# A change to a kernel

A Trainium2 kernel in raw Bass. Each change is traced through the code before it is run; then its result is given, and at the end why.

## The inputs

From the reference program:

~~~python
D_MODEL = 2048
BATCH = 1
SEQ = 256
DEPTH = 1
MIX_WIDTH = D_MODEL
RWKV_WIDTH = MIX_WIDTH // 2
CONV_WIDTH = MIX_WIDTH - RWKV_WIDTH
HEAD_DIM = 64
RWKV_HEADS = RWKV_WIDTH // HEAD_DIM
CONV_GROUPS = CONV_WIDTH // HEAD_DIM
CONV_K = 3
DECAY_LORA = max(32, int(round(1.8 * RWKV_WIDTH ** 0.5 / 32)) * 32)
AAA_LORA = max(32, int(round(1.8 * RWKV_WIDTH ** 0.5 / 32)) * 32)
GATE_LORA = max(32, int(round(0.6 * RWKV_WIDTH ** 0.8 / 32)) * 32)
RWKV_COLS = 3 * RWKV_WIDTH + DECAY_LORA + AAA_LORA + GATE_LORA
CONV_COLS = 3 * CONV_WIDTH
IN_COLS = RWKV_COLS + CONV_COLS
NORM_EPS = 1e-6
GN_EPS = 64e-5
PEER_HEADS = 8
N_KEYS = 128
N_EXPERTS = N_KEYS * N_KEYS
PEER_QUERY_DIM = 256
PEER_HALF = PEER_QUERY_DIM // 2
PEER_TOPK = 16
PEER_TOKEN_BLOCK = 128
kernel_name = 'hybrid_rwkv7_shortconv_peer_layer'
_drawn_inputs = setup_inputs
def setup_inputs(seed: int = 0) -> dict:
    key = jax.random.key(seed)
    ks = jax.random.split(key, 32)
    L, D = DEPTH, D_MODEL
    nrm = lambda k, shape, std: jax.random.normal(k, shape, jnp.float32) * std
    return {
        'x': nrm(ks[0], (BATCH, SEQ, D), 1.0),
        'c': nrm(ks[1], (BATCH, D), 1.0),
        'ada_w': nrm(ks[2], (L, D, 6 * D), 0.5 * D ** -0.5),
        'ada_b': nrm(ks[3], (L, 6 * D), 0.01),
        'pre_mix_w': 1.0 + nrm(ks[4], (L, D), 0.02),
        'post_mix_w': 1.0 + nrm(ks[5], (L, D), 0.02),
        'w_in': nrm(ks[6], (L, D, IN_COLS), D ** -0.5),
        'rwkv_mix': jax.random.uniform(ks[7], (L, RWKV_COLS), jnp.float32),
        'w0': -1.0 + nrm(ks[8], (L, RWKV_WIDTH), 0.5),
        'w_up': nrm(ks[9], (L, DECAY_LORA, RWKV_WIDTH), 0.1),
        'a0': nrm(ks[10], (L, RWKV_WIDTH), 0.1),
        'a_up': nrm(ks[11], (L, AAA_LORA, RWKV_WIDTH), 0.5 * AAA_LORA ** -0.5),
        'g_up': nrm(ks[12], (L, GATE_LORA, RWKV_WIDTH), GATE_LORA ** -0.5),
        'k_k': 0.85 + nrm(ks[13], (L, RWKV_WIDTH), 0.05),
        'k_a': 1.0 + nrm(ks[14], (L, RWKV_WIDTH), 0.05),
        'r_k': nrm(ks[15], (L, RWKV_HEADS, HEAD_DIM), 0.1),
        'ln_x_w': 1.0 + nrm(ks[16], (L, RWKV_WIDTH), 0.02),
        'ln_x_b': nrm(ks[17], (L, RWKV_WIDTH), 0.01),
        'conv_w': nrm(ks[18], (L, CONV_K, CONV_WIDTH), CONV_K ** -0.5),
        'conv_norm_w': 1.0 + nrm(ks[19], (L, CONV_WIDTH), 0.02),
        'w_out': nrm(ks[20], (L, MIX_WIDTH, D), MIX_WIDTH ** -0.5),
        'pre_ffn_w': 1.0 + nrm(ks[21], (L, D), 0.02),
        'post_ffn_w': 1.0 + nrm(ks[22], (L, D), 0.02),
        'w_q': nrm(ks[23], (L, D, PEER_HEADS * PEER_QUERY_DIM), D ** -0.5),
        'sub_keys_1': nrm(ks[24], (L, PEER_HEADS, N_KEYS, PEER_HALF), PEER_HALF ** -0.5),
        'sub_keys_2': nrm(ks[25], (L, PEER_HEADS, N_KEYS, PEER_HALF), PEER_HALF ** -0.5),
        'expert_u': nrm(ks[26], (L, N_EXPERTS, D), D ** -0.5),
        'expert_v': nrm(ks[27], (L, N_EXPERTS, D), (PEER_HEADS * PEER_TOPK) ** -0.5),
    }
def setup_inputs(seed=0):
    import zlib
    import numpy as np
    out = dict(_drawn_inputs(seed))
    spreads = {}
    factors = {'k_k': 2.943, 'ln_x_w': 3.373, 'ln_x_b': 5.758, 'post_ffn_w': 8.0}
    for name, (base, spread) in spreads.items():
        noise = np.random.default_rng([zlib.crc32(name.encode()), seed]).standard_normal(out[name].shape)
        drawn = base * np.exp(spread * noise) if base else spread * noise
        out[name] = __import__('jax').numpy.asarray(drawn.astype(out[name].dtype))
    for name, factor in factors.items():
        out[name] = (out[name] * factor).astype(out[name].dtype)
    return out
~~~

## The kernel

This version passes the check below. Parts that the changes do not touch are left out, as marked.

~~~python
from contextlib import ExitStack
import math
import numpy as np
import concourse.bass as bass
from concourse import mybir
ALU = mybir.AluOpType
ACT = mybir.ActivationFunctionType
AX = mybir.AxisListType
F32 = mybir.dt.float32
I32 = mybir.dt.int32
U32 = mybir.dt.uint32
BF16 = mybir.dt.bfloat16
P = 128
D = 2048
T = 256
TB = T // P
KC = D // P
VECS = 6
VEC_ORDER = (1, 0, 2, 3, 4, 5)
SL = 2048
RING = 8
GROUP = 512
KT = 4
TILES = KC // KT
ZS = T + 1
R, K, V, B, C, X_ = range(6)
WSLOTS = 6
LORA = 3
PAIRS = 8
# ... lines 30 to 32 left out
NCH = T // CH
LEVELS = 6
DECAY = math.exp(-0.5)
HEADS, TOPK, NKEYS = 8, 16, 128
KTOP = HEADS * TOPK
# ... lines 38 to 43 left out
C_PMW, C_PFW, C_PG1, C_PG2, C_AB, C_C, C_ML, C_PP = 0, 16, 32, 48, 64, 160, 176, 180
NCOL = C_PP + PAIRS * PC
ACT_K = [k for k in range(KC) if k // 2 % 2 == 0]
VEC_K = [k for k in range(KC) if k // 2 % 2 == 1]
ACT_H = " ".join(f"h{k}" for k in ACT_K)
VEC_H = " ".join(f"h{k}" for k in VEC_K)
OUT_K = tuple(k for k in range(KC) if k % PAIRS != PAIRS - 1) + (PAIRS - 1, KC - 1)
OUT_BANKS = ((6, 7), (0, 1), (2, 3), (0, 1))
class Steps:
    def __init__(self, sem, names, lead=False):
        self.sem, self.names, self.per = sem, names.split(), len(names.split())
        assert len(set(self.names)) == self.per
        self.lead = self.per if lead else 0
        self.next = 0
    def at(self, name, i=0):
        return i * self.per + (self.lead + self.names.index(name) + 1)
    def done(self, ins, name):
        assert self.names[self.next % self.per] == name, (self.names[self.next % self.per], name)
        self.next += 1
        return ins.then_inc(self.sem, 1)
def build_layer(nc, x, cols, ada, w_in, w_tail, lora_up, keys,
                u_dense, u_rows, v_dense, v_rows, out):
    with ExitStack() as ctx:
# ... lines 67 to 75 left out
        def view(a, *shape):
            n = int(np.prod(shape))
            v = arena[:, a:a + n]
            if len(shape) == 2:
                v = v.rearrange("p (a b) -> p a b", a=shape[0])
            if len(shape) == 3:
                v = v.rearrange("p (a b c) -> p a b c", a=shape[0], b=shape[1])
            return v
        def new(*shape):
            return view(take(int(np.prod(shape))), *shape)
        def sem(name):
            return ctx.enter_context(nc.semaphore(name))
        def bank(b, lo=0, hi=512):
            return ps[:, b * 512 + lo:b * 512 + hi]
# ... lines 90 to 95 left out
        colp = new(NCOL)
        ident, ones = new(P), new(P)
# ... lines 98 to 100 left out
        m0T, strict, incl = new(P), new(P), new(CH)
        cst = new(4)
        silu_c, tmp16 = new(KC), new(KC)
        modc = new(VECS, KC)
# ... lines 105 to 110 stand in the diff
        yT_at = take(0)
        yT = new(KC, T)
        z_at = take(0)
        z = new(6, ZS)
        tz, sgz = new(T), new(2, T)
        kv = view(z_at, KC, P)
        acc_at = take(0)
        acc = new(D)
        g_at = take(0)
        xn = new(TB, D)
# ... lines 121 to 143 left out
        X, XT, T1 = new(NCH, P), new(NCH, P), new(NCH, P)
# ... lines 145 to 151 left out
        xs = new(TB, D)
        mixrow = new(TB, D)
        gw1 = new(D)
        junk_at = take(0)
        junk = new(D)
# ... lines 157 to 164 left out
        dense = view(dense_at, TB, NKEYS, P)
# ... lines 166 to 174 left out
        eq = new(2 * TOPK, TOPK)
        topv, pos, hi_u, lo_u, hi_f, lo_f = (new(2, TOPK) for _ in range(6))
        iota, minus_p = new(P), new(1)
# ... lines 178 to 180 left out
        idx2T = new(T)
        ident_h = new(P // 2).bitcast(BF16)
        idx1_h = [new(KTOP // 2).bitcast(BF16) for _ in range(TB)]
        actv, wv = new(TB, KTOP), new(TB, KTOP)
        assert take(0) <= ring_at + 3 * SL
        row_at = take(0)
        u_row = [new(GU) for _ in range(UROWS)]
        tile_at += [take(KU * P), take(KU * P)]
        assert take(0) <= dense_at, (take(0), dense_at)
        u_tile = [view(a, KU, P) for a in tile_at]
        gate, idx1f, idx2f = (view(front_at + n * TB * KTOP, TB, KTOP) for n in range(3))
        val1T, wT = (view(front_at + (3 + n) * TB * KTOP, T) for n in range(2))
# ... lines 193 to 200 stand in the diff
        land = [sem(f"slot_landed{s}") for s in range(RING)]
        early_land = [sem(f"early_landed{s}") for s in range(ADA_SLOTS - 2)]
        w_used, ada_used = sem("weight_tile_used"), sem("ada_tile_used")
        x_in, cols_in, keys_in, lw_in = sem("x_in"), sem("cols_in"), sem("keys_in"), sem("lora_up_in")
# ... lines 205 to 209 left out
        v0 = Steps(sem("vec_prologue"), "den rec silu " + " ".join(before_small(0)) + " xn0 xn1 " + " ".join(
            " ".join([n for n in group_sums(g) if n not in before_small(g)] +
                     (before_small(g + 1) if g + 1 < EG else []) + [f"m{g} s{g} n{g}"]) for g in range(EG)) +
            " zero dl0 dl1 dl2 ml0 ml1 ml2 res1 reset sg")
        a0 = Steps(sem("act_prologue"), "expc sq0 sq1 ln exp " + " ".join(f"e{k}" for k in range(0, KC, 2)) + " " +
                   " ".join(f"h{k}" for k in range(KC)) + " tanh za tg")
        p0 = Steps(sem("pe_prologue"), "w0 " + " ".join(f"tr{k}" for k in range(0, KC, 2)) + " " +
                   " ".join(f"c{g - 1} w{g}" for g in range(1, EG)) + f" c{EG - 1}")
        vm = Steps(sem("vec_mixing"), "akt rk rbk bon " + " ".join(f"XT{m} c{m - 1}" for m in (1, 2, 3)) +
                   " XT4 XT5 qp2 et g s2 s3 yc yn aff addb yg cout")
        am = Steps(sem("act_mixing"), "lt vtok atok btok ktok X0 T1_1 u1 X1 T1_2 X2 T1_3 X3 T1_4 X4 T1_5 qp1 f0 f1 f2 lnc rsc y lny rsy")
        pm = Steps(sem("pe_mixing"), "lt akt vtr atr btr ktr Xt0 u1 bon " + " ".join(f"T1_{m} X{m}" + (f" Xt{m}" if m < LEVELS - 1 else "") for m in range(1, LEVELS)) +
                   " qp g_ et conv f s2 s3 y mean var")
        gm = Steps(sem("pool_mixing"), "XT0a XT0 m1 u m2 m3 m4 m5 cyb csq sqy")
        vn = Steps(sem("vec_next"), "pp npp zr zk zv kkr den sig cs cse kk kka t1 kf ab0 ab1 bb0 bb1 rk")
        an = Steps(sem("act_next"), "ew ea gT vb0 vb1 Wt Wi We lnk rn")
        pn = Steps(sem("pe_next"), "wa g kks", lead=True)
        gn = Steps(sem("pool_next"), "dr dk dv kk2 kb0 kb1 rt")
        mod_sum, mod_out = sem("modulation_turned"), sem("modulation_columns")
# ... lines 229 to 238 stand in the diff
        vr = sem("vec_routing")
        gates, picked = sem("gate_scores_ready"), sem("experts_picked")
        ar = sem("act_routing")
        numbers = sem("numbers_made")
# ... lines 243 to 252 left out
        turned, turn_out = sem("one_hot_turned"), sem("turned_one_hot_evacuated")
        wT_ps, wT_out = sem("weights_turned"), sem("turned_weights_evacuated")
        pool_w, vec_w = sem("weighted_one_hot_by_pool"), sem("weighted_one_hot_by_vec")
        token_ps, token_out = sem("token_weights_ready"), sem("token_weights_evacuated")
        v_land = [sem(f"v_row_landed{s}") for s in range(len(v_row))]
# ... lines 258 to 277 left out
        def _(sp):
            for q in range(2 * KC):
# ... lines 280 to 282 left out
                sp.dma_start(dst, ada[q]).then_inc(landed, 16)
# ... lines 284 to 287 left out
            for q in range(2):
                early_free(sp, 2 * KC - 2 + q)
                sp.dma_start(ring[:, WSLOTS + q, :], ada[2 * KC + q]).then_inc(land[WSLOTS + q], 16)
            sp.wait_ge(p0.sem, p0.at("tr14"))
            sp.dma_start(lw.rearrange("p a b -> p (a b)"), lora_up[0]).then_inc(lw_in, 16)
            for t in range(3):
                m = WSLOTS + t
                sp.wait_ge(w_used, m - WSLOTS + 1)
                sp.dma_start(ring[:, m % WSLOTS, :], w_in[m]).then_inc(land[m % WSLOTS], 16)
            def round_loads(i, last):
                if not last:
                    sp.wait_ge(pn.sem, pn.at("g", i))
                    sp.dma_start(lw.rearrange("p a b -> p (a b)"), tile_of(lora_up, i + 1)).then_inc(lw_in, 16)
                for t in range(8):
                    if t < 6 and not last:
                        sp.wait_ge(w_used, i * 6 + (LORA + 6 + t - WSLOTS + 1))
                        s = (LORA + t) % WSLOTS
                        sp.dma_start(ring[:, s, :], tile_of(w_in, i * 6 + (LORA + 6 + t))).then_inc(land[s], 16)
                    if last and t < 6:
                        sp.wait_ge(w_used, LORA + 6 * PAIRS - WSLOTS + t + 1)
                        s = (LORA + t) % WSLOTS
                        sp.dma_start(ring[:, s, :], w_tail[t]).then_inc(land[s], 16)
                    if t < 6 or not last:
                        sp.wait_ge(ada_used, i * 8 + (2 + t - 1))
                        s = WSLOTS + t % 2
                        sp.dma_start(ring[:, s, :], tile_of(ada, i * 8 + (2 * KC + 2 + t))).then_inc(land[s], 16)
# ... lines 314 to 318 left out
            for e in (vm, am, pm, gm):
                sp.wait_ge(e.sem, PAIRS * e.per)
            sp.dma_start(xs[:, :, :], x.rearrange("(b p) n -> p b n", p=P)).then_inc(x_in, 16)
            sp.dma_start(kv.rearrange("p a b -> p (a b)"), keys).then_inc(keys_in, 16)
            for n in range(6, 22):
                m = LORA + 6 * PAIRS + n
                sp.wait_ge(w_used, m - WSLOTS + 1)
                sp.dma_start(ring[:, m % WSLOTS, :], w_tail[n]).then_inc(land[m % WSLOTS], 16)
            def query_tile(q):
                sp.dma_start(q_slot[q % len(q_slot)], w_tail[22 + q]).then_inc(q_land[q % len(q_slot)], 16)
            def product_tile(j):
                sp.dma_start(u_tile[j % len(u_tile)].rearrange("p a b -> p (a b)"), u_dense[j]).then_inc(tile_land[j % len(u_tile)], 16)
            sp.wait_ge(w_used, WOUT + 16)
            sp.wait_ge(ada_used, NADA)
            sp.wait_ge(m_out, 8)
# ... lines 334 to 340 stand in the diff
                query_tile(q)
                if 5 <= q < 9:
                    product_tile(q - 5)
            for j in range(4, NKEYS):
                sp.wait_ge(tile_ps, j - 3)
                product_tile(j)
            for j in range(NKEYS, 2 * NKEYS):
                sp.wait_ge(tile_ps, j - 3)
                sp.dma_start(u_tile[j % len(u_tile)].rearrange("p a b -> p (a b)"), v_dense[j - NKEYS]).then_inc(tile_land[j % len(u_tile)], 16)
                if j - 4 == NKEYS + (TB + 1) * D // P:
                    sp.wait_ge(stored, 16)
                    sp.dma_start(xf[:, :, :], rows_of(out)).then_inc(x_in, 16)
            for tb in range(TB):
                for h, c in enumerate(OUT_COLS):
                    sp.wait_ge(fin_v, 2 * tb + h + 1)
                    sp.dma_start(out[tb * P:(tb + 1) * P, c], xf[:, tb, c]).then_inc(stored, 16)
            sp.wait_ge(stored, 16 * (2 * TB + 1))
        @block.gpsimd
        def _(pool):
# ... lines 360 to 460 left out
                    out=row, out_offset=None, in_=table[:, :],
                    in_offset=bass.IndirectOffsetOnAxis(ap=i32(idx[:, b, k:k + 1]), axis=0)).then_inc(landed, 16)
            pool.wait_ge(w_used, WOUT + 16 + 2)
            nc.gpsimd.iota(iota, [[1, P]], base=0, channel_multiplier=0, allow_small_or_imprecise_dtypes=True).then_inc(numbers, 1)
# ... lines 465 to 478 stand in the diff
                    pool.wait_ge(picked, n // (2 * TOPK) + 1)
                if n >= UROWS:
                    pool.wait_ge(u_dot, n - UROWS + 1)
                gather(u_row[n % UROWS], u_rows, b, k, u_land[n % UROWS])
                if n >= WEIGH_AT:
                    weigh(n - WEIGH_AT)
            for n in range(TB * KTOP):
                b, k = divmod(n, KTOP)
                if n == 0:
                    pool.wait_ge(tile_ps, NKEYS)
                elif n < len(v_row):
                    pool.wait_ge(u_dot, TB * KTOP - UROWS + n)
# ... lines 491 to 498 stand in the diff
        def _(act):
            act.dma_start(colp, cols).then_inc(cols_in, 16)
            act.dma_start(xn[:, :, :], x.rearrange("(b p) n -> p b n", p=P)).then_inc(x_in, 16)
            act.wait_ge(cols_in, 16)
            a0.done(nc.scalar.activation(tmp16, colp[:, C_C:C_C + KC], ACT.Exp, scale=-1.0), "expc")
            act.wait_ge(x_in, 16)
            for b in range(TB):
                a0.done(nc.scalar.activation(ring_junk(b), xn[:, b, :], ACT.Square, accum_out=ss[:, b:b + 1]), f"sq{b}")
            act.wait_ge(consts, NCONST)
            act.wait_ge(a0.sem, a0.at("sq1"))
            a0.done(nc.scalar.activation(lns[:, 0:2], ss[:, 0:2], ACT.Ln, bias=cst[:, 0:1], scale=1.0 / D), "ln")
            act.wait_ge(a0.sem, a0.at("ln"))
            a0.done(nc.scalar.activation(rstd[:, 0:2], lns[:, 0:2], ACT.Exp, scale=-0.5), "exp")
            for k in range(0, KC, 2):
                act.wait_ge(p0.sem, p0.at(f"tr{k}"))
                a0.done(nc.scalar.activation(hT[:, k:k + 2, :], bank3((k // 2) % 4, 2), ACT.Copy), f"e{k}")
            for k in range(KC):
                act.wait_ge(v0.sem, v0.at(f"n{k // EK}"))
                act.wait_ge(a0.sem, a0.at(f"e{k - k % 2}"))
                a0.done(nc.scalar.activation(hT[:, k, :], hT[:, k, :], ACT.Identity,
                                             bias=modc[:, 1, k:k + 1], scale=s1c[:, k:k + 1]), f"h{k}")
            def z_copy(m, dst):
                act.wait_ge(w_used, m + 1)
                nc.scalar.activation(dst, bank(6 + z_bank[0] % 2, 0, T), ACT.Copy).then_inc(z_out, 1)
                z_bank[0] += 1
            def z_copy_first(m, dst):
                act.wait_ge(w_used, m + 1)
# ... lines 526 to 620 left out
            with act.Fori(0, 3) as it:
                for half in range(2):
                    act_round(it * 2 + half, half, False)
            act_round(6, 0, False)
# ... lines 625 to 648 stand in the diff
                act.wait_ge(p2.sem, p2.at(f"tr{k - k % 2}"))
                a2.done(nc.scalar.activation(h2T[:, k, :], bank(k // 2, k % 2 * T, k % 2 * T + T), ACT.Identity,
                                             bias=modc[:, 3, k:k + 1], scale=s2c[:, k:k + 1]), f"h{k}")
            for g in range(4):
                act.wait_ge(w_used, WOUT + 16 + 4 * (g + 1))
                for h in range(2):
                    nc.scalar.activation(qT[:, 4 * g + 2 * h:4 * g + 2 * h + 2, :], bank3(2 * (g % 2) + h, 2), ACT.Copy).then_inc(q_out, 1)
                if g == 0:
                    act.wait_ge(p2.sem, p2.at("rows"))
                    a2.done(nc.scalar.activation(junk[:, 0:GU], ps[:, 2048:2048 + GU], ACT.Copy), "rows")
# ... lines 659 to 663 left out
            for j in range(NKEYS):
# ... lines 665 to 669 left out
                nc.scalar.activation(dense[:, :, j, :], bank(5 + j % 2, 0, T).rearrange("p (b t) -> p b t", b=TB), ACT.Copy).then_inc(tile_out, 1)
            act.wait_ge(idxT_ps, 1)
            nc.scalar.activation(idx2T, bank(7, 0, T), ACT.Copy).then_inc(idxT_out, 1)
            for c in range(2 * 4):
# ... lines 674 to 676 left out
                nc.scalar.activation(gv, gv, ACT.Exp).then_inc(ar, 1)
            def one_hot(q):
# ... lines 679 to 682 left out
                nc.scalar.activation(h, bank(0), ACT.Abs, bias=minus_p).then_inc(hot_out, 1)
                act.wait_ge(hot_out, 2 * q + 1)
                nc.scalar.activation(h, h, ACT.Relu, bias=ones[:, 0:1], scale=-1.0).then_inc(hot_out, 1)
# ... lines 686 to 688 left out
            def keep_turned(q):
                act.wait_ge(turned, q + 1)
                nc.scalar.activation(by_token(q), bank(7).rearrange("p (t k) -> p k t", t=4), ACT.Copy).then_inc(turn_out, 1)
            def keep_weights(q):
                act.wait_ge(token_ps, q + 1)
                nc.scalar.activation(by_token(q), bank(token_bank(q)).rearrange("p (t k) -> p k t", t=4), ACT.Copy).then_inc(token_out, 1)
            def gelu(b):
                act.wait_ge(act_done, b + 1)
                nc.scalar.activation(wv[:, b, :], actv[:, b, :], ACT.Gelu).then_inc(gelu_done, 1)
            def square(src, col, w):
                nc.scalar.activation(squares[:, 0:w], src, ACT.Square, accum_out=ss[:, col:col + 1]).then_inc(fin_a, 1)
            def norm(b, n):
                act.wait_ge(fin_a, n)
                nc.scalar.activation(ss[:, 14 + b:15 + b], ss[:, 8 + b:9 + b], ACT.Identity, bias=ss[:, 12 + b:13 + b]).then_inc(fin_a, 1)
                act.wait_ge(fin_a, 4 * (b + 1))
                nc.scalar.activation(lns[:, 12 + b:13 + b], ss[:, 14 + b:15 + b], ACT.Ln, bias=cst[:, 0:1], scale=1.0 / D).then_inc(fin_a, 1)
                act.wait_ge(fin_a, 4 * (b + 1) + 1)
                nc.scalar.activation(rstd[:, 12 + b:13 + b], lns[:, 12 + b:13 + b], ACT.Exp, scale=-0.5).then_inc(fin_a, 1)
            for q in range(T // 4):
                if q == P // 4 + 3:
                    gelu(0)
                one_hot(q)
                if q:
                    keep_turned(q - 1)
                if q > P // 4 + LAG:
# ... lines 714 to 721 stand in the diff
            act.wait_ge(gw2_ps, 1)
            nc.scalar.activation(gw2[:, 0:3 * GROUP], ps[:, 2 * GROUP:5 * GROUP], ACT.Copy).then_inc(gw2_out, 1)
            nc.scalar.activation(gw2[:, 3 * GROUP:], bank(7), ACT.Copy).then_inc(gw2_out, 1)
            act.wait_ge(tile_ps, NKEYS + (D + GU) // P)
            act.wait_ge(v_sum, KTOP)
            square(total[0], 12, GU)
            act.wait_ge(fin_a, 1)
            act.wait_ge(tile_ps, 2 * NKEYS)
            square(sums(0), 8, KU * P)
# ... lines 731 to 734 left out
            act.wait_ge(v_sum, TB * KTOP)
# ... lines 736 to 738 left out
        def _(pe):
            mm = nc.tensor.matmul
            def columns(v, out_bank, at):
                for k in range(KC):
                    last = mm(bank(out_bank, at + k, at + k + 1), v[:, k * P:(k + 1) * P], ones[:, 0:1], start=True, stop=True)
                return last
# ... lines 745 to 772 left out
            pe.wait_ge(v0.sem, v0.at("xn1"))
# ... lines 774 to 787 left out
            for m in range(LORA + 3):
# ... lines 789 to 792 left out
                last.then_inc(w_used, 1)
# ... lines 794 to 801 left out
            def first_quarter(n):
                m, q = LORA + 3 + n // 4, n % 4
                if q == 0:
                    pe.wait_ge(land[m % WSLOTS], 16 * (m // WSLOTS + 2))
# ... lines 806 to 808 left out
                if q == 3:
                    last.then_inc(w_used, 1)
            pe.sem_inc(pn.sem, pn.lead)
            def next_a(j, first=False):
# ... lines 813 to 821 left out
                mm(bank(1, 0, T), lw[:, 2, :], sgz[:, 0, :], start=True, stop=False)
                pn.done(mm(bank(1, 0, T), lw[:, 3, :], sgz[:, 1, :], start=False, stop=True), "g")
            def next_b(j):
                pe.wait_ge(gn.sem, gn.at("kk2", j))
                pe.wait_ge(an.sem, an.at("gT", j))
                pn.done(mm(bank(1, 0, T), bones, kk2, start=True, stop=True), "kks")
            def turn_half(h):
                for k in range(KC // 2):
# ... lines 830 to 842 stand in the diff
                S = pm
                state = [0]
                def fill(point):
                    while last_round and state[0] < OUT_AT[point]:
# ... lines 847 to 851 left out
                    while not last_round and state[0] < FILL_AT[point]:
                        t, e = divmod(state[0], 8)
                        slot, b = (LORA + t) % WSLOTS, 6 + (LORA + t) % 2
                        if e == 0:
                            pe.wait_ge(land[slot], i * 16 + 16 * ((LORA + 6 + t) // WSLOTS + 2))
                            pe.wait_ge(z_out, i * 6 + (LORA + 6 + t - 1))
                        last = eighth(slot, b, e)
                        if e == 7:
                            last.then_inc(w_used, 1)
# ... lines 861 to 931 left out
                pe.wait_ge(vm.sem, vm.at("s2", i))
# ... lines 933 to 971 left out
            def groups(g, b0):
                for j in range(TILES):
                    m, q = WOUT + 16 + 4 * g + j, 4 * g + j - 6
                    if q < 0:
                        pe.wait_ge(land[m % WSLOTS], 16 * (m // WSLOTS + 2))
# ... lines 977 to 980 left out
                    for kk in range(KT):
                        k = j * KT + kk
                        if g == 0:
                            e, n = (a2, max(k, 1)) if k in ACT_K else (v2, max(k, 3))
                            if k == 0:
                                pe.wait_ge(v2.sem, v2.at("h3"))
# ... lines 987 to 990 left out
                    last.then_inc(w_used, 1)
                    if g and j == 0:
                        score(g - 1)
            def rows(col, banks):
                for k in range(KC):
                    last = mm(bank(banks[k // 4], k % 4 * P, k % 4 * P + P), col[:, k:k + 1].broadcast_to([P, P]), ident, start=True, stop=True)
# ... lines 997 to 1001 left out
            pe.wait_ge(v2.sem, v2.at("ga1"))
            p2.done(rows(gcol[:, 0, :], (2, 3, 4, 5)), "gate1")
            for g in range(1, 4):
                if g == 2:
# ... lines 1006 to 1023 stand in the diff
                    pe.wait_ge(keys_in, 16)
                    pe.wait_ge(a2.sem, a2.at("rows"))
                for b in range(TB):
                    if g >= 2:
                        pe.wait_ge(sc_out, 2 * (g - 2) + b + 1)
                    for c in range(4 * g, 4 * g + 4):
                        last = mm(bank(4 + 2 * (g % 2) + b, (c % 4) * P, (c % 4) * P + P), qT[:, c, b * P:(b + 1) * P], kv[:, c, :], start=True, stop=True)
                    last.then_inc(sc_ps, 1)
            def h_rows(b, at):
                for k in range(KU, KC):
# ... lines 1034 to 1044 left out
            h_rows(1, GU).then_inc(h_ps, 1)
# ... lines 1046 to 1074 left out
            def turn_one_hot(q):
                pe.wait_ge(turn_out, q) if q else pe.wait_ge(idxT_out, 1)
                for i in range(4):
                    last = nc.tensor.transpose(bank(7, i * P, (i + 1) * P), hot[q % 2][:, i, :], ident)
                last.then_inc(turned, 1)
            def turn_products(b):
                pe.wait_ge(picked_out, (b + 1) * P)
                nc.tensor.transpose(bank(1 - b, 2 * P, 3 * P), val1T[:, b * P:(b + 1) * P], ident).then_inc(valT_ps, 1)
            def turn_weights(b):
# ... lines 1084 to 1100 stand in the diff
            for q in range(T // 4):
                if q + 1 < T // 4:
                    spread_keys(q + 1)
                key_rows(q)
# ... lines 1105 to 1109 left out
                if q >= P // 4 + LAG:
# ... lines 1111 to 1117 left out
            pe.wait_ge(token_out, T // 4)
            for j in range(NKEYS):
# ... lines 1120 to 1126 left out
                if j == D // P - 1:
                    rows(gcol[:, 1, :], (2, 3, 4, 7)).then_inc(gw2_ps, 1)
        @block.vector
        def _(dve):
            V = nc.vector
            tt, ts, stt = V.tensor_tensor, V.tensor_scalar, V.scalar_tensor_tensor
# ... lines 1133 to 1171 left out
            dve.wait_ge(a0.sem, a0.at("exp"))
# ... lines 1173 to 1241 left out
            def vec_round(i, par, last):
# ... lines 1243 to 1305 left out
                if par and not last:
                    reduce_half(1, i)
                    dve.wait_ge(mod_red, i + 3)
                    V.tensor_copy(mod_row(i), modt).then_inc(mod_out, 1)
# ... lines 1310 to 1314 left out
            with dve.Fori(0, 3) as it:
                mod_row = lambda i: modc[:, bass.ds(it + 2, 1), :].rearrange("p a b -> p (a b)")
# ... lines 1317 to 1319 left out
            vec_round(7, 1, True)
            dve.wait_ge(mod_out, 3)
            v2.done(tt(flat(modc[:, 2:5, :]), flat(modc[:, 2:5, :]), colp[:, C_AB + 2 * KC:C_AB + 5 * KC], ALU.add), "s2a")
            dve.wait_ge(v2.sem, v2.at("s2a"))
# ... lines 1324 to 1348 stand in the diff
            nr = [0]
            def r(ins):
                nr[0] += 1
                return ins.then_inc(vr, 1)
# ... lines 1353 to 1355 left out
            def top16(src, vals, where, rep, between):
                r(V.max(vals[:, 0:8], src))
# ... lines 1358 to 1412 left out
            def dots(lo, hi):
                for n in range(lo, hi):
                    b, k = divmod(n, KTOP)
                    if n == EARLY:
                        dve.wait_ge(h_ps, 1)
                    row = u_row[n % UROWS]
                    dve.wait_ge(u_land[n % UROWS], 16 * (n // UROWS + 1))
                    h = junk[:, 0:GU] if n < EARLY else ps[:, b * GU:(b + 1) * GU]
                    stt(row, row, 1.0, h, ALU.mult, ALU.mult, accum_out=actv[:, b, k:k + 1]).then_inc(u_dot, 1)
            def pick(q):
                dve.wait_ge(y_ps, q + 1)
                for i in range(4):
                    t = 4 * q + i
                    keyed = bank(5 + q % 2, i * P, (i + 1) * P)
                    stt(keyed, iota, idx2T[:, t:t + 1], keyed, ALU.is_equal, ALU.mult, accum_out=val1T[:, t:t + 1]).then_inc(picked_out, 1)
            dve.wait_ge(w_used, WOUT + 16 + 2)
# ... lines 1429 to 1431 left out
            dve.wait_ge(a2.sem, a2.at("rows"))
            ndot, calls = [0], [0]
# ... lines 1434 to 1440 left out
            dots(ndot[0], LATE)
            ndot[0] = LATE
            def activations(b):
                dve.wait_ge(u_dot, (b + 1) * KTOP)
                dve.wait_ge(valT_ps, b + 1)
                tt(actv[:, b, :], bank(1 - b, 2 * P, 3 * P), actv[:, b, :], ALU.add).then_inc(act_done, 1)
            def weights(b):
                dve.wait_ge(gelu_done, b + 1)
                tt(wv[:, b, :], wv[:, b, :], gate[:, b, :], ALU.mult).then_inc(wv_done, 1)
            def keep_weights(b):
# ... lines 1451 to 1462 stand in the diff
                b, k = divmod(n, KTOP)
                dve.wait_ge(v_land[n % len(v_row)], 16 * (n // len(v_row) + 1))
                row, w = v_row[n % len(v_row)], wv[:, b, k:k + 1]
                if k == 0:
                    dve.wait_ge(wv_done, b + 1)
                    ts(total[b], row, w, None, ALU.mult).then_inc(v_sum, 1)
                else:
                    dve.wait_ge(v_sum, n)
                    stt(total[b], row, w, total[b], ALU.mult, ALU.add).then_inc(v_sum, 1)
                nsum[0] += 1
            def gate_sums_of(b):
                dve.wait_ge(tile_ps, 2 * NKEYS)
                tt(ff[b][:, 0:KU * P], sums(b), gw2[:, 0:KU * P], ALU.mult).then_inc(gated, 1)
            def gate_total(b):
                dve.wait_ge(v_sum, (b + 1) * KTOP)
                tt(ff[b][:, KU * P:], total[b], gw2[:, KU * P:], ALU.mult).then_inc(gated, 1)
            def finish(b):
                dve.wait_ge(fin_a, 4 * (b + 1) + 2)
                dve.wait_ge(gated, 3 + b)
                dve.wait_ge(x_in, 48)
                for c in OUT_COLS:
                    stt(xf[:, b, c], ff[b][:, c], rstd[:, 12 + b:13 + b], xf[:, b, c], ALU.mult, ALU.add).then_inc(fin_v, 1)
            dve.wait_ge(idxT_out, 1)
            for q in range(T // 4):
                pick(q)
                if q in (2, 4):
                    gate_sums(q // 2 - 1)
                if q == P // 4:
                    activations(0)
                if q == P // 4 + 3:
# ... lines 1493 to 1511 stand in the diff
                    dve.wait_ge(gw2_out, 2)
                    gate_total(0)
                add_row()
            gate_sums_of(1)
            dve.wait_ge(fin_a, 2)
            gate_sums_of(0)
            while nsum[0] < TB * KTOP:
                add_row()
# ... lines 1520 to 1523 left out
WOUT = LORA + 6 * PAIRS
FILL_AT = dict(atr=2, ktr=4, Xt0=5, T1_1=6, X1=7, Xt1=9, T1_2=10, X2=11, Xt2=13, T1_3=14, X3=15, Xt3=17, T1_4=18, X4=19, Xt4=21, T1_5=22, X5=24,
               qp=26, f=28, s2=30, s3=32, y=34, wa=38, end=48)
OUT_AT = dict(atr=0, ktr=0, Xt0=0, T1_1=1, X1=2, Xt1=2, T1_2=3, X2=4, Xt2=4, T1_3=5, X3=6, Xt3=6, T1_4=7, X4=8, Xt4=8, T1_5=9, X5=10,
              qp=10, f=11, s2=12, s3=12, y=12, wa=13, end=14)
TILES_AT = {"T1_1": 0, "T1_2": 1, "T1_3": 1, "T1_4": 2, "T1_5": 2, "qp": 3, "f": 3, "y": 4, "wa": 4, "end": 6}
KU = 7
# ... lines 1531 to 1542 stand in the diff
    import concourse.bacc as bacc
    from concourse.bass_utils import run_bass_kernel_spmd as run
    f = lambda a: np.asarray(a)
    as_cols = lambda v: v.reshape(-1, P).T
# ... lines 1547 to 1549 left out
    ab = f(ada_b)[0].reshape(VECS, D)
# ... lines 1551 to 1594 left out
~~~

## The check

Each version is built for the chip and then run in the instruction-level simulator with its race detector on. The run must end, and the outputs must be finite and agree with the reference within bounds. A version can fail by a data race, a semaphore race, a deadlock, NaN or inf, wrong values, a read of memory that it has not written, or a refusal by the build. The simulator fills memory that was never written with NaN and refuses most reads of bytes that still belong to an earlier tile. The race detector takes semaphore waits and drains, with what follows from them, as order. Queue order serves between TensorE's matmuls and transposes, except in the row-tile case below; on another engine it does not order a compute instruction's write after an earlier compute instruction's read, whatever the distance. It also counts as data races, when nothing orders them, two engines on one PSUM bank and 32-partition quadrant, reads included; two matmuls from different row tiles of one tiling mode into one bank and quadrant; and two Pool instructions in which different Q7 cores both read or both write the same 16 partitions, the cores being counted from each operand's start partition. A wait on an engine's compute instruction covers its earlier compute instructions. Most reads of SBUF or PSUM bytes last written under another tensor's name are refused, padding included.

## Change 1, to the kernel above

~~~diff
--- before.py
+++ after.py
@@ -105,6 +105,7 @@
         s1c, s2c = new(KC), new(KC)
         gcol = new(2, KC)
         ss, lns, rstd = new(16), new(16), new(16)
+        sx, bias = new(TB, 4), new(4)
         modt = new(KC)
         ring_at = take(0)
         ring = new(RING, SL)
@@ -193,8 +194,12 @@
         q_slot = [ring[:, 7, :], view(yT_at, D), view(yT_at + D, D), gw1]
         total = [view(b * GU, GU) for b in range(TB)]
         v_row = [view(TB * GU, GU)] + [u_row[(n + TB * KTOP - UROWS) % UROWS] for n in range(UROWS)]
-        pick_w = [eq.rearrange("p (a b) c -> p a (b c)", a=4), view((TB + 1) * GU, 4, P)]
-        assert (TB + 1) * GU + 4 * P <= KC * T
+        spare = ring_at + 2 * KU * P
+        assert spare + 2 * P <= ring_at + SL
+        pick_w = [[eq[:, 8 * i:8 * (i + 1), :].rearrange("p a b -> p (a b)") for i in range(4)],
+                  [view((TB + 1) * GU + i * P, P) for i in range(4)],
+                  [idx1f[:, 0, :], view((TB + 1) * GU + 4 * P, P), view(spare, P), view(spare + P, P)]]
+        assert (TB + 1) * GU + 5 * P <= KC * T
         gw2, xf = view(half_at[0], D), view(half_at[0] + D, TB, D)
         ff = [view(half_at[0] + (TB + 1) * D, D), view(half_at[1], D)]
         squares = view(half_at[1] + D, D)
@@ -229,10 +234,11 @@
         mod_red = sem("modulation_half_reduced")
         zeroed = sem("blocks_zeroed")
         m_out = sem("mix_evacuated")
-        a2 = Steps(sem("act_output"), "gw1 ln exp sqx0 ln0 exp0 sqx1 ln1 exp1 " + ACT_H + " rows")
-        v2 = Steps(sem("vec_output"), "s2a s2 ga1 sq0 sq1 mx0 mx1 m5 ga2 xn0 xn1 " + VEC_H)
+        a2 = Steps(sem("act_output"), "gw1 " + " ".join(f"lnm{b} expm{b} sx{b}0 sx{b}1 sx{b}2 sx{b}3 ln{b} exp{b}" for b in range(TB)) + " " + ACT_H + " rows")
+        v2 = Steps(sem("vec_output"), "s2a s2 ga1 " + " ".join(f"sq{b} sb{b} mx{b}0 mx{b}1 mx{b}2 mx{b}3 {'m5 ga2 ' * b}sy{b} sz{b} xn{b}0 xn{b}1" for b in range(TB)) + " " + VEC_H)
         p2 = Steps(sem("pe_output"), "gate1 " + " ".join(f"tr{k}" for k in range(0, KC, 2)) + " rows")
         m_sq = sem("mix_squares_summed")
+        first_block = sem("first_block_of_mix_ready")
         q_out = sem("queries_evacuated")
         zl_zero = sem("lora_zero_column")
         sc_ps, sc_out = sem("scores_ready"), sem("scores_evacuated")
@@ -334,7 +340,7 @@
             for q in range(4):
                 query_tile(q)
             rows_of = lambda a: a.rearrange("(b p) n -> p b n", p=P)
-            sp.wait_ge(v2.sem, v2.at("mx1"))
+            sp.wait_ge(v2.sem, v2.at("mx13"))
             sp.dma_start(rows_of(out), xs[:, :, :]).then_inc(stored, 16)
             for q in range(4, 10):
                 sp.wait_ge(w_used, WOUT + 16 + 6 + q - 3)
@@ -465,14 +471,15 @@
             nc.gpsimd.iota(minus_p, [[1, 1]], base=0, channel_multiplier=-1, allow_small_or_imprecise_dtypes=True).then_inc(numbers, 1)
             pool.wait_ge(w_used, WOUT + 16 + 5)
             def weigh(q):
-                if q == 0:
-                    pool.wait_ge(wT_out, 1)
-                if q >= 2:
-                    pool.wait_ge(token_ps, q - 1)
-                for i in range(4):
+                if q % (P // 4) == 0:
+                    pool.wait_ge(wT_out, 4 * q // P + 1)
+                if q >= len(pick_w):
+                    pool.wait_ge(token_ps, q - len(pick_w) + 1)
+                for i in POOL_TOKENS[4 * q // P]:
                     t = 4 * q + i
-                    nc.gpsimd.tensor_scalar(pick_w[q % 2][:, i, :], iota, idx2T[:, t:t + 1], wT[:, t:t + 1],
-                                            ALU.is_equal, ALU.mult).then_inc(pool_w, 1)
+                    last = nc.gpsimd.tensor_scalar(pick_w[q % len(pick_w)][i], iota, idx2T[:, t:t + 1], wT[:, t:t + 1],
+                                                   ALU.is_equal, ALU.mult)
+                last.then_inc(pool_w, 1)
             for n in range(TB * KTOP):
                 b, k = divmod(n, KTOP)
                 if k % (2 * TOPK) == 0:
@@ -491,8 +498,12 @@
                 else:
                     pool.wait_ge(v_sum, n - len(v_row) + 1)
                 gather(v_row[n % len(v_row)], v_rows, b, k, v_land[n % len(v_row)])
-                if TB * KTOP - WEIGH_AT + n < P // 4:
-                    weigh(TB * KTOP - WEIGH_AT + n)
+                if n == 0:
+                    for q in range(TB * KTOP - WEIGH_AT, P // 4):
+                        weigh(q)
+                if n == len(v_row) + ROWS_BEFORE - 1:
+                    for q in range(P // 4, T // 4):
+                        weigh(q)
         def ring_junk(b):
             return yT.rearrange("p a b -> p (a b)")[:, b * D:(b + 1) * D]
         @block.scalar
@@ -625,24 +636,29 @@
             act_round(7, 1, True)
             act.wait_ge(p2.sem, p2.at("gate1"))
             a2.done(nc.scalar.activation(gw1, ps[:, 1024:3072], ACT.Copy), "gw1")
-            for g in range(4):
+            def mix_square(g, b):
+                if g or b:
+                    act.wait_ge(m_sq, 2 * g + b)
+                nc.scalar.activation(junk[:, 0:GROUP], bank(OUT_BANKS[g][b]), ACT.Square, accum_out=ss[:, b * 4 + g:b * 4 + g + 1]).then_inc(m_sq, 1)
+            for g in range(3):
                 act.wait_ge(w_used, WOUT + 4 * (g + 1))
                 for b in range(TB):
-                    if g or b:
-                        act.wait_ge(m_sq, 2 * g + b)
-                    nc.scalar.activation(junk[:, 0:GROUP], bank(OUT_BANKS[g][b]), ACT.Square, accum_out=ss[:, b * 4 + g:b * 4 + g + 1]).then_inc(m_sq, 1)
-            act.wait_ge(v2.sem, v2.at("sq1"))
-            a2.done(nc.scalar.activation(lns[:, 2:4], ss[:, 8:10], ACT.Ln, bias=cst[:, 0:1], scale=1.0 / D), "ln")
-            act.wait_ge(a2.sem, a2.at("ln"))
-            a2.done(nc.scalar.activation(rstd[:, 2:4], lns[:, 2:4], ACT.Exp, scale=-0.5), "exp")
-            act.wait_ge(m_sq, 8)
+                    mix_square(g, b)
             for b in range(TB):
-                act.wait_ge(v2.sem, v2.at(f"mx{b}"))
-                if b:
-                    act.wait_ge(a2.sem, a2.at("sqx0"))
-                a2.done(nc.scalar.activation(junk, xs[:, b, :], ACT.Square, accum_out=ss[:, 10 + b:11 + b]), f"sqx{b}")
-                act.wait_ge(a2.sem, a2.at(f"sqx{b}"))
-                a2.done(nc.scalar.activation(lns[:, 4 + b:5 + b], ss[:, 10 + b:11 + b], ACT.Ln, bias=cst[:, 0:1], scale=1.0 / D), f"ln{b}")
+                act.wait_ge(w_used, WOUT + 16) if b else act.wait_ge(first_block, 1)
+                mix_square(3, b)
+                act.wait_ge(v2.sem, v2.at(f"sb{b}"))
+                act.wait_ge(m_sq, 7 + b)
+                a2.done(nc.scalar.activation(lns[:, 2 + b:3 + b], ss[:, 4 * b + 3:4 * b + 4], ACT.Ln, bias=bias[:, b:b + 1], scale=1.0 / D), f"lnm{b}")
+                act.wait_ge(a2.sem, a2.at(f"lnm{b}"))
+                a2.done(nc.scalar.activation(rstd[:, 2 + b:3 + b], lns[:, 2 + b:3 + b], ACT.Exp, scale=-0.5), f"expm{b}")
+                for g in range(4):
+                    c = slice(g * GROUP, (g + 1) * GROUP)
+                    act.wait_ge(v2.sem, v2.at(f"mx{b}{g}"))
+                    a2.done(nc.scalar.activation(junk[:, c], xs[:, b, c], ACT.Square, accum_out=sx[:, b, g:g + 1]), f"sx{b}{g}")
+                act.wait_ge(v2.sem, v2.at(f"sz{b}"))
+                act.wait_ge(a2.sem, a2.at(f"sx{b}3"))
+                a2.done(nc.scalar.activation(lns[:, 4 + b:5 + b], sx[:, b, 3:4], ACT.Ln, bias=bias[:, 2 + b:3 + b], scale=1.0 / D), f"ln{b}")
                 act.wait_ge(a2.sem, a2.at(f"ln{b}"))
                 a2.done(nc.scalar.activation(rstd[:, 4 + b:5 + b], lns[:, 4 + b:5 + b], ACT.Exp, scale=-0.5), f"exp{b}")
             for k in ACT_K:
@@ -714,8 +730,9 @@
                     keep_weights(q - P // 4 - LAG - 1)
             keep_turned(T // 4 - 1)
             for q in range(P // 4 - LAG - 1, P // 4):
+                if q == P // 4 - LAG + 2:
+                    gelu(1)
                 keep_weights(q)
-            gelu(1)
             nc.scalar.preload_act_table_set("natural_log_exp_and_others")
             for q in range(P // 4, T // 4):
                 keep_weights(q)
@@ -830,13 +847,16 @@
                     last = nc.tensor.transpose(bank(2 + k // 4, k % 4 * P, k % 4 * P + P),
                                                acc[:, (h * KC // 2 + k) * P:(h * KC // 2 + k + 1) * P], ident)
                 last.then_inc(mod_sum, 1)
+            def out_block(g, n, b):
+                m = WOUT + 4 * g + n // KT
+                if n % KT == 0 and b == 0:
+                    pe.wait_ge(land[m % WSLOTS], 16 * (m // WSLOTS + 2))
+                w = ring[:, m % WSLOTS, n % KT * GROUP:(n % KT + 1) * GROUP]
+                return mm(bank(OUT_BANKS[g][b]), yT[:, OUT_K[n], b * P:(b + 1) * P], w, start=(n == 0), stop=(n == KC - 1))
             def out_chunk(g, n):
                 m = WOUT + 4 * g + n // KT
-                if n % KT == 0:
-                    pe.wait_ge(land[m % WSLOTS], 16 * (m // WSLOTS + 2))
-                w = ring[:, m % WSLOTS, n % KT * GROUP:(n % KT + 1) * GROUP]
                 for b in range(TB):
-                    last = mm(bank(OUT_BANKS[g][b]), yT[:, OUT_K[n], b * P:(b + 1) * P], w, start=(n == 0), stop=(n == KC - 1))
+                    last = out_block(g, n, b)
                 if n % KT == KT - 1:
                     last.then_inc(w_used, 1)
             def pe_round(i, par, last_round):
@@ -1006,18 +1026,32 @@
                     pe.wait_ge(a2.sem, a2.at("gw1"))
                 if g == 3:
                     pe.wait_ge(m_out, 4)
+                    break
                 for n in range(KC):
                     out_chunk(g, n)
+            for b in range(TB):
+                for n in range(KC):
+                    last = out_block(3, n, b)
+                    if b and n % KT == KT - 1:
+                        last.then_inc(w_used, 1)
+                if not b:
+                    last.then_inc(first_block, 1)
             pe.wait_ge(ada_used, NADA)
-            columns(acc, 4, 0).then_inc(mod_sum, 1)
+            columns(acc, 7, 0).then_inc(mod_sum, 1)
+            def turn_normed(b, k):
+                return nc.tensor.transpose(bank(k // 2, k % 2 * T + b * P, k % 2 * T + b * P + P), mixrow[:, b, k * P:(k + 1) * P], ident)
+            pe.wait_ge(v2.sem, v2.at("xn01"))
             pe.wait_ge(m_out, 8)
-            pe.wait_ge(v2.sem, v2.at("m5"))
-            for b in range(TB):
-                pe.wait_ge(v2.sem, v2.at(f"xn{b}"))
-                for k in range(KC):
-                    last = nc.tensor.transpose(bank(k // 2, k % 2 * T + b * P, k % 2 * T + b * P + P), mixrow[:, b, k * P:(k + 1) * P], ident)
-                    if b == TB - 1 and k % 2:
-                        p2.done(last, f"tr{k - 1}")
+            for k in range(KC):
+                if k == KC - 2:
+                    pe.wait_ge(v2.sem, v2.at("m5"))
+                turn_normed(0, k)
+            for k in range(KC):
+                if k % (KC // 2) == 0:
+                    pe.wait_ge(v2.sem, v2.at(f"xn1{k // (KC // 2)}"))
+                last = turn_normed(1, k)
+                if k % 2:
+                    p2.done(last, f"tr{k - 1}")
             def score(g):
                 pe.wait_ge(q_out, 2 * (g + 1))
                 if g == 0:
@@ -1084,17 +1118,14 @@
                 pe.wait_ge(wv_done, b + 1)
                 nc.tensor.transpose(bank(1 - b, 3 * P, 4 * P), wv[:, b, :], ident).then_inc(wT_ps, 1)
             def token_weights(q):
-                if q < P // 4:
-                    pe.wait_ge(pool_w, 4 * (q + 1))
-                    pe.wait_ge(token_out, q) if q else None
-                    pe.wait_ge(turn_out, q + 1)
-                else:
-                    pe.wait_ge(vec_w, 4 * (q - P // 4 + 1))
-                    pe.wait_ge(token_out, q - 1)
-                    pe.wait_ge(turn_out, q + 1)
+                pe.wait_ge(pool_w, q + 1)
+                pe.wait_ge(vec_w, q + 1)
+                pe.wait_ge(turn_out, q + 1)
+                if token_before(q):
+                    pe.wait_ge(token_out, token_before(q))
                 for i in range(4):
                     b, t = divmod(4 * q + i, P)
-                    last = mm(bank(token_bank(q), i * P, (i + 1) * P), dense[:, b, :, t], pick_w[q % 2][:, i, :], start=True, stop=True)
+                    last = mm(bank(token_bank(q), i * P, (i + 1) * P), dense[:, b, :, t], pick_w[q % len(pick_w)][i], start=True, stop=True)
                 last.then_inc(token_ps, 1)
             pe.wait_ge(u_dot, KTOP)
             spread_keys(0)
@@ -1324,25 +1355,39 @@
             v2.done(stt(s2c, modc[:, 4, :], 1.0, colp[:, C_PFW:C_PFW + KC], ALU.add, ALU.mult), "s2")
             v2.done(tt(gcol[:, 0, :], modc[:, 2, :], colp[:, C_PG1:C_PG1 + KC], ALU.mult), "ga1")
             dve.wait_ge(a2.sem, a2.at("gw1"))
-            for g in range(4):
+            def mix_gate(g, b):
                 c = slice(g * GROUP, (g + 1) * GROUP)
+                dve.wait_ge(m_sq, 2 * g + b + 1)
+                tt(mixrow[:, b, c], bank(OUT_BANKS[g][b]), gw1[:, c], ALU.mult).then_inc(m_out, 1)
+            for g in range(3):
                 for b in range(TB):
-                    dve.wait_ge(m_sq, 2 * g + b + 1)
-                    tt(mixrow[:, b, c], bank(OUT_BANKS[g][b]), gw1[:, c], ALU.mult).then_inc(m_out, 1)
+                    mix_gate(g, b)
+            dve.wait_ge(x_in, 32)
             for b in range(TB):
-                v2.done(V.tensor_reduce(ss[:, 8 + b:9 + b], ss[:, 4 * b:4 * b + 4], AX.X, ALU.add), f"sq{b}")
-            dve.wait_ge(a2.sem, a2.at("exp"))
-            dve.wait_ge(x_in, 32)
-            dve.wait_ge(m_out, 8)
-            for b in range(TB):
-                v2.done(stt(xs[:, b, :], mixrow[:, b, :], rstd[:, 2 + b:3 + b], xs[:, b, :], ALU.mult, ALU.add), f"mx{b}")
-            dve.wait_ge(mod_sum, 7)
-            v2.done(tt(modc[:, 5, :], bank(4, 0, KC), colp[:, C_AB + 5 * KC:C_AB + 6 * KC], ALU.add), "m5")
-            dve.wait_ge(v2.sem, v2.at("m5"))
-            v2.done(tt(gcol[:, 1, :], modc[:, 5, :], colp[:, C_PG2:C_PG2 + KC], ALU.mult), "ga2")
-            for b in range(TB):
+                dve.wait_ge(m_sq, 5 + b)
+                v2.done(V.tensor_reduce(ss[:, 8 + b:9 + b], ss[:, 4 * b:4 * b + 3], AX.X, ALU.add), f"sq{b}")
+                dve.wait_ge(v2.sem, v2.at(f"sq{b}"))
+                v2.done(ts(bias[:, b:b + 1], ss[:, 8 + b:9 + b], 1.0 / D, cst[:, 0:1], ALU.mult, ALU.add), f"sb{b}")
+                mix_gate(3, b)
+                dve.wait_ge(a2.sem, a2.at(f"expm{b}"))
+                for g in range(4):
+                    c = slice(g * GROUP, (g + 1) * GROUP)
+                    dve.wait_ge(m_out, 7 + b) if g == 3 else dve.wait_ge(m_out, 5 + b)
+                    v2.done(stt(xs[:, b, c], mixrow[:, b, c], rstd[:, 2 + b:3 + b], xs[:, b, c], ALU.mult, ALU.add), f"mx{b}{g}")
+                if b:
+                    dve.wait_ge(mod_sum, 7)
+                    v2.done(tt(modc[:, 5, :], bank(7, 0, KC), colp[:, C_AB + 5 * KC:C_AB + 6 * KC], ALU.add), "m5")
+                    dve.wait_ge(v2.sem, v2.at("m5"))
+                    v2.done(tt(gcol[:, 1, :], modc[:, 5, :], colp[:, C_PG2:C_PG2 + KC], ALU.mult), "ga2")
+                dve.wait_ge(a2.sem, a2.at(f"sx{b}2"))
+                v2.done(V.tensor_reduce(ss[:, 10 + b:11 + b], sx[:, b, 0:3], AX.X, ALU.add), f"sy{b}")
+                dve.wait_ge(v2.sem, v2.at(f"sy{b}"))
+                v2.done(ts(bias[:, 2 + b:3 + b], ss[:, 10 + b:11 + b], 1.0 / D, cst[:, 0:1], ALU.mult, ALU.add), f"sz{b}")
                 dve.wait_ge(a2.sem, a2.at(f"exp{b}"))
-                v2.done(ts(mixrow[:, b, :], xs[:, b, :], rstd[:, 4 + b:5 + b], None, ALU.mult), f"xn{b}")
+                for h in range(2):
+                    c = slice(h * D // 2, (h + 1) * D // 2)
+                    dve.wait_ge(v2.sem, v2.at(f"mx{b}3"))
+                    v2.done(ts(mixrow[:, b, c], xs[:, b, c], rstd[:, 4 + b:5 + b], None, ALU.mult), f"xn{b}{h}")
             for k in VEC_K:
                 dve.wait_ge(p2.sem, p2.at(f"tr{k - k % 2}"))
                 v2.done(ts(h2T[:, k, :], bank(k // 2, k % 2 * T, k % 2 * T + T), s2c[:, k:k + 1], modc[:, 3, k:k + 1], ALU.mult, ALU.add), f"h{k}")
@@ -1451,12 +1496,15 @@
                 dve.wait_ge(wT_ps, b + 1)
                 V.tensor_copy(wT[:, b * P:(b + 1) * P], bank(1 - b, 3 * P, 4 * P)).then_inc(wT_out, 1)
             def weigh(q):
-                if q == P // 4:
-                    dve.wait_ge(wT_out, 2)
-                dve.wait_ge(token_ps, q - 1)
+                if q % (P // 4) == 0:
+                    dve.wait_ge(wT_out, 4 * q // P + 1)
+                if q >= len(pick_w):
+                    dve.wait_ge(token_ps, q - len(pick_w) + 1)
                 for i in range(4):
                     t = 4 * q + i
-                    ts(pick_w[q % 2][:, i, :], iota, idx2T[:, t:t + 1], wT[:, t:t + 1], ALU.is_equal, ALU.mult).then_inc(vec_w, 1)
+                    if i not in POOL_TOKENS[4 * q // P]:
+                        last = ts(pick_w[q % len(pick_w)][i], iota, idx2T[:, t:t + 1], wT[:, t:t + 1], ALU.is_equal, ALU.mult)
+                last.then_inc(vec_w, 1)
             nsum = [0]
             def add_row():
                 n = nsum[0]
@@ -1493,19 +1541,23 @@
                     weights(0)
                 if q == P // 4 + 4:
                     keep_weights(0)
-                if q >= P // 4 or q % 4:
-                    dots(ndot[0], min(ndot[0] + 1, TB * KTOP))
-                    ndot[0] = min(ndot[0] + 1, TB * KTOP)
-            dots(ndot[0], TB * KTOP)
+                if q % 8 in (1, 3, 4, 6, 7) if q < P // 4 else q % 8 != 7:
+                    dots(ndot[0], ndot[0] + 1)
+                    ndot[0] += 1
+                if q >= P // 4 + LAG - 1:
+                    weigh(q - P // 4 - LAG + 1)
+            assert ndot[0] == TB * KTOP
             activations(1)
+            for q in range(P // 4 - LAG + 1, P // 4):
+                weigh(q)
+            add_row()
             add_row()
             weights(1)
-            add_row()
+            while nsum[0] < ROWS_BEFORE:
+                add_row()
             keep_weights(1)
             for q in range(P // 4, T // 4):
                 weigh(q)
-                if q % 3 == 2:
-                    add_row()
             while nsum[0] < TB * KTOP - 2:
                 if nsum[0] == KTOP + P // 2:
                     dve.wait_ge(tile_ps, NKEYS + (TB + 2) * D // P)
@@ -1531,12 +1583,20 @@
 GU = D - KU * P
 UROWS = 6
 EARLY = 48
-LATE = TB * KTOP - 60
+LATE = TB * KTOP - 48
 LAG = 6
-WEIGH_AT = LATE + 36
+WEIGH_AT = LATE + 30
+ROWS_BEFORE = 4
+POOL_TOKENS = ((2, 3), (3,))
 OUT_COLS = (slice(0, KU * P), slice(KU * P, D))
 def token_bank(q):
-    return 1 if q < P // 4 else 2 + q % 2
+    return 1 if q < P // 4 - LAG else 5 + q % 2 if q < P // 4 else 2 + q % 3
+def token_before(q):
+    if q < P // 4 - LAG:
+        return q
+    if q < P // 4:
+        return q - 1 if q >= P // 4 - LAG + 2 else 0
+    return q - 2 if q >= P // 4 + 3 else 0
 def kernel(x, c, ada_w, ada_b, pre_mix_w, post_mix_w, w_in, rwkv_mix, w0, w_up, a0, a_up, g_up, k_k, k_a, r_k,
            ln_x_w, ln_x_b, conv_w, conv_norm_w, w_out, pre_ffn_w, post_ffn_w, w_q, sub_keys_1, sub_keys_2,
            expert_u, expert_v):
~~~

### Trace

1. Hunks in order.
- `sx` and `bias`: 12 new fp32 columns.
- `pick_w`: from two slots to three slots of four [P,128] pieces (eq, arena columns 3456 to 4096, `idx1f`, two at `spare`).
- `a2`/`v2` step names are per token block; new semaphore `first_block`.
- SP waits on `mx13`.
- Pool `weigh` does only `POOL_TOKENS`, with one increment of `pool_w` per q; its calls move (WEIGH_AT, n == 0, n == 10).
- Act: block-wise squares and norms; `gelu(1)` moves earlier.
- PE: `out_block`, m5 columns to bank 7, new waits before the transposes, `token_weights` waits on both `pool_w` and `vec_w`.
- Vector: block-wise mix, its own `weigh` for all q, a thinner `dots` schedule.
- Constants: LATE=208, WEIGH_AT=238, ROWS_BEFORE=4, new `token_bank` and `token_before`.

2. Step names. For b=0 `v2` has sq0 sb0 mx00..mx03 sy0 sz0 xn00 xn01; for b=1, `m5 ga2` stand after mx13. The code calls `done` in that order. `a2` gives lnm, expm, sx0..3, ln, exp per block, as the code does. The asserts in `done` hold.

3. Is bank 0 of group 3 safe? PE waits `m_out` 4, so group 1 has left banks 0 and 1. PE writes block 0 to bank 0 and increments `first_block`, then writes bank 1 while Act and Vector read bank 0. The banks differ. Act's `mix_square(3, 0)` waits `first_block`; the vector gate waits `m_sq` 7, so the two readers do not overlap. Block 1 waits `w_used` WOUT+16, then `m_sq` 8.

4. Norm arithmetic. `sq0` waits `m_sq` 5, which is (g=2, b=0), and sums columns 0..2. `bias = sum/D + eps`, and Ln takes column 3 times 1/D plus bias: the full mean square. Act waits `sb{b}` and `m_sq` 7+b. The second norm does the same with `sx{b}2` for Vector and `sx{b}3` for Act. `sx{b}0` rewrites junk[0:512] after `m_sq` 7+b; `mix_square(3,1)` comes after the `sx03` wait.

5. mixrow and banks. `mx{b}{g}` waits `m_out` 5+b for g<3 and 7+b for g=3; the counts are (2,0)=5, (2,1)=6, (3,0)=7, (3,1)=8. `xn{b}{h}` overwrites mixrow after `mx{b}3`. Does the transpose hit the m5 columns? They are in bank 7; k=14 is the first transpose there and waits `m5`. Banks 0 to 6 are free after `m_out` 8. `gw1`, reloaded as a query slot, is held by SP's `m_out` 8.

6. pick_w space: GU = 2048-896 = 1152; 3*1152+640 = 4096 = KC*T. `spare + 256 = ring_at + 2048`, exactly SL. Reuse: both writers wait `token_ps` q-2, meaning q-3 has been multiplied. Both wait `wT_out` 1 first; by then PE is past its u tiles. The last readers of `idx1f` are in left-out lines, so nothing is charged.

7. Token banks. q<26 uses bank 1 and waits `token_out` q. q=26 and 27 go to banks 5 and 6 without a `token_out` wait; `vec_w` 27 is signalled after pick(63), so the picks are done with those banks. q=28 waits `token_out` 27. From 32 on the banks are 4,2,3; q=35 waits `token_out` 33. The h rows in banks 2 to 4 were last read by dots that precede weigh(32) on Vector. No overlap.

8. Can the four engines progress together in the q loop? Vector at q does pick(q), perhaps a dot, then weigh(q-37). Dots before the loop: 208. For q<32, five in eight give 20, so 228. From 32 on, every q with q%8 != 7 adds one; total 28, so 256 and the assert holds.

9. Pool side. `gather` for n waits `u_dot` n-5, and `weigh(n - 238)` follows gather n. So Pool's weigh(j) needs `u_dot` >= 233+j, for j<=17. weigh(17) comes after gather 255, which waits `u_dot` 250.

10. PE side. The loop does spread_keys(q+1), key_rows(q), and under `if q >= P // 4 + LAG` the token work. The call itself is left out, but its index is pinned by printed lines: it starts at q=38, Act's `keep_weights(q - P // 4 - LAG - 1)` follows one trip later, Act's tail starts at 25, and `token_bank` switches at 26. So trip q runs token_weights(q-38). It waits `pool_w` q-37, hence Pool's weigh(q-38). TensorE takes its matmuls in program order, so key_rows(q+1) comes behind it.

11. Vector pick(q) waits `y_ps` q+1, from key_rows(q), behind token_weights(q-39), behind Pool weigh(q-39), which needs `u_dot` 194+q. What has Vector done before pick(q)?
- q=40: needs 234, has 228+7=235. Passes.
- q=48: needs 242, has 228+14=242. Passes exactly.
- q=55: needs 249, has 228+21=249 (32..38, 40..46, 48..54). Passes exactly.
- q=56: needs 250. Trip 55 has 55%8 == 7, so it adds no dot; has 249. Fails by one.

12. Cross-check on the old code: LATE=196, 24 dots for q<32 give 220, WEIGH_AT=232. The need is 188+q, and 220+(q-32) = 188+q. It held, exactly so for q=39 to 62, so the model fits a version that passes.

13. Could something else release q=56? Only `dots` increments `u_dot`, and dot 249 stands after pick(56) on Vector. Pool waits in gather(255) for 250 and cannot reach weigh(17). PE waits in token_weights(17) for `pool_w` 18; Vector's own share, weigh(17), was done at q=54. key_rows(56) is not issued, so pick(56) waits for `y_ps` 57. The cycle Vector, PE, Pool, Vector is closed whatever the timing.

14. Vector's own weigh waits, in case an earlier stop exists: weigh(j) at q=j+37 waits `token_ps` j-2, from PE trip q-2, which needs `u_dot` 230+j. At q=54, 247 against 249. They hold, so pick(56) is the first stop.

15. The tail order (products of block 1 against token weights 26..31) lies in left-out lines and would be met later.

16. Weighing: the norm and bank changes close on their waits. The thinner dot schedule with WEIGH_AT=238 leaves Vector one dot short at q=56, on every schedule. The remaining doubt is the unprinted call in PE's loop. The forecast is a deadlock.

Verdict before the run: it deadlocks (chance of passing: 12 in 100).

### Result

The version deadlocked.

~~~text
DeadlockException: Deadlock detected!
simulate(): machine quiescent with 18 timeline(s) still parked — deadlock:
  core 0 I-13311: parked on SemWait { wait: SyncWait { sync_type: semaphore, id: 173, ant_name: Some("key_rows_ready"), wait_mode: sem_ge_imm, wait_value: Some(57), wait_reg: None }, receive_overhead_ns: 7 }
  core 0 I-2500: parked on SemWait { wait: SyncWait { sync_type: semaphore, id: 162, ant_name: Some("u_row_multiplied"), wait_mode: sem_ge_imm, wait_value: Some(250), wait_reg: None }, receive_overhead_ns: 8 }
  core 0 I-5030: parked on SemWait { wait: SyncWait { sync_type: semaphore, id: 182, ant_name: Some("token_weights_ready"), wait_mode: sem_ge_imm, wait_value: Some(18), wait_reg: None }, receive_overhead_ns: 8 }
[cut]
~~~

## Trying a fix

Steps 11 and 13 found it: pick(56) waits for `key_rows_ready` 57, Pool's gather 255 for `u_row_multiplied` 250, Act's keep_weights(17) for `token_weights_ready` 18. Pool must reach weigh(17) with 249 dots; lowering `WEIGH_AT` by one does so and keeps the sum of 256.

~~~diff
--- before.py
+++ after.py
@@ -1586,5 +1586,5 @@
 LATE = TB * KTOP - 48
 LAG = 6
-WEIGH_AT = LATE + 30
+WEIGH_AT = LATE + 29
 ROWS_BEFORE = 4
 POOL_TOKENS = ((2, 3), (3,))
~~~

Pool's weigh(j) now follows gather 237+j and needs 232+j dots: weigh(17) needs 249, which stand before pick(56), and weigh(18) needs 250, which stand before pick(57). From weigh(19) on no dot is needed. The early weigh(0) waits for `wT_out`, given at trip 36 without a later gather. The range after gather 0 follows the constant. The left-out PE tail must turn block 1's products before token_weights(27); that is the main risk. Chance of passing: 77 in 100.

The patched version passed the check.

The run confirms that the ring is gone and, in the simulator, that the left-out tail order holds; the patched version was not run on a chip. The patch cures the fault and adds no wait. It gives up one gather of lead before each in-loop weighing by Pool, and leaves no spare dot at trips 56 and 57. Moving one of Vector's dots to an earlier trip could also serve. "From weigh(19) on no dot is needed" means none beyond 250.

## Why change 1 failed

The rule: a count that one engine waits for must be reached by increments that stand before the other engine's dependent wait. Here the count is the one in Pool's `pool.wait_ge(u_dot, n - UROWS + 1)`, and `WEIGH_AT` sets which gather, and so which count, stands before each `weigh`. Before the change, Vector added a dot on every trip from P // 4 on, so need and supply rose together. No timing frees the ring, so a chip running this program would hang too (not run).

The trace in hindsight. The forecast was right. Steps 11 and 13 decided it, and they hold. Step 10 inferred PE's token-weight trip from neighbouring lines because the call is left out; the parked waits fit that inference. Step 12's cross-check against the passing code recounts correctly. The patched version settles step 15's doubt about the tail order for the simulator, together with the norm, bank and `pick_w` changes of steps 3 to 7, since it keeps them all.

To carry over. When a change thins one engine's work per trip or moves the index at which another engine joins, tabulate for every trip the count the wait needs against the count already made, particularly after each skipped trip.
